# A change to a kernel

A Trainium2 kernel in raw Bass. Each change is traced through the code before it is run; then its result is given, and at the end why.

## The inputs

From the reference program:

~~~python
D_MODEL = 1024
BATCH = 1
SEQ = 512
DEPTH = 1
HEAD_DIM = D_MODEL // 16
RET_HEADS = 8
NSA_HEADS = 8
NSA_KV_GROUPS = 2
HEADS_PER_GROUP = NSA_HEADS // NSA_KV_GROUPS
RET_WIDTH = RET_HEADS * HEAD_DIM
NSA_WIDTH = NSA_HEADS * HEAD_DIM
MIX_WIDTH = RET_WIDTH + NSA_WIDTH
KV_WIDTH = NSA_KV_GROUPS * HEAD_DIM
RET_CHUNK = 128
RET_ROPE_BASE = 10000.0
NSA_ROPE_BASE = 500000.0
ROPE_DIM = HEAD_DIM // 4
CMP_BLOCK = 32
CMP_STRIDE = 16
CMP_HIDDEN = 256
SLC_BLOCK = 64
SLC_TOPK = 16
WINDOW = 512
NSA_QBLK = 64
NEG = -1e30
BIG = 1e9
EPS = 1e-6
SPLITS = (RET_WIDTH, RET_WIDTH, RET_WIDTH, RET_WIDTH, NSA_WIDTH, 6 * KV_WIDTH, 3 * NSA_HEADS, NSA_WIDTH)
PROJ_WIDTH = sum(SPLITS)
MEM_LEN = 256
CONV_CH = 512
CONV_GROUPS = 8
CONV_WIDTH = 3
MOBA_HEADS = 8
MOBA_HEAD_DIM = 64
MOBA_WIDTH = MOBA_HEADS * MOBA_HEAD_DIM
MOBA_BLOCK = 256
MOBA_TOPK = 3
MOBA_QCHUNK = 16
MEM_HEADS = 4
MEM_HEAD_DIM = 128
MEM_WIDTH = MEM_HEADS * MEM_HEAD_DIM
N_BRANCH = 3
IN_COLS = sum(IN_SPLITS)
def setup_inputs(seed=0):
    out = dict(first_inputs(seed))
    for name, value in second_inputs(seed + 1).items():
        if name != "x":
            out[name + "_2"] = value
    return out
def setup_inputs(seed=0):
    import zlib
    import numpy as np
    out = dict(_drawn_inputs(seed))
    spreads = {}
    factors = {'g_post': 2.691,
     'cmp_pe_k': 8.0,
     'cmp_pe_v': 6.545,
     'g_mix_2': 3.185,
     'b_gate_2': 8.0,
     'conv_b_2': 26.444,
     'moba_q_gain_2': 32.975,
     'moba_k_gain_2': 32.206,
     'g_mem_2': 8.0,
     'memq_gain_2': 8.0,
     'memk_gain_2': 8.0,
     'g_ffn_2': 16.209,
     'ffn_conv_b_2': 22.848}
    for name, (base, spread) in spreads.items():
        noise = np.random.default_rng([zlib.crc32(name.encode()), seed]).standard_normal(out[name].shape)
        drawn = base * np.exp(spread * noise) if base else spread * noise
        out[name] = __import__('jax').numpy.asarray(drawn.astype(out[name].dtype))
    for name, factor in factors.items():
        out[name] = (out[name] * factor).astype(out[name].dtype)
    return out
~~~

## The kernel

This version passes the check below. Parts that the changes do not touch are left out, as marked.

~~~python
from contextlib import ExitStack
import numpy as np
import concourse.bass as bass
from concourse import mybir
ALU = mybir.AluOpType
ACT = mybir.ActivationFunctionType
F32 = mybir.dt.float32
F32R = mybir.dt.float32r
BF16 = mybir.dt.bfloat16
I32 = mybir.dt.int32
AX_X = mybir.AxisListType.X
P = 128
S = 512
D = 1024
NT = S // P
H = 8
DH = 64
# ... lines 18 to 31 left out
C_ID = C_TRI + P
# ... lines 33 to 43 left out
    pair = lambda v: np.tile(v, 2)[:, None]
# ... lines 45 to 49 left out
    return np.ascontiguousarray(np.concatenate(parts, axis=1))
# ... lines 51 to 79 left out
        self.beats, self.steps, self.units, self.src = [], [], [], []
# ... lines 81 to 90 left out
    def step(self, start, mid=False, **s):
        s["k"], s["place"] = len(self.steps), (start, bool(mid))
        self.steps.append(s)
        self.beats[start]["mid" if mid else "steps"].append(s["k"])
        return s["k"]
# ... lines 96 to 102 left out
def spread(pl, todo, b, mid, last, last_mid, also=()):
# ... lines 104 to 106 left out
        b, mid = (b, 0) if mid else (b + 1, 1)
# ... lines 108 to 119 left out
def make_plan():
    pl = Plan()
    step, beats = pl.step, pl.beats
    b0 = {}
    for name, c0, n in PANELS1:
        b0[name] = pl.panel(name, "A", c0, [("w_in", 512 * i, c0, n) for i in range(2)], base=[0, 4], n=n)
# ... lines 126 to 131 left out
    def nop(b, mid=True):
        step(b, mid=mid, kind="nop")
# ... lines 134 to 150 left out
    todo = [dict(kind="cmp", j=t) for t in range(NT)]
# ... lines 152 to 154 left out
    for name in ("RQ", "RK"):
        for j in range(NT):
            b = b0[name] + 4 + j
            also[b + 1, 1] = dict(kind="tr", to=name.lower(), j=j, nb=4, beat=b)
    spread(pl, todo, b0["RQ"] + 1, 0, b0["NG"] + 2, 0, also)
    nop(b0["NG"] + 3)
    nop(b0["NG"] + 3, 0)
# ... lines 162 to 185 stand in the diff
    nop(wo[0] + 10)
    nop(wo[0] + 10, 0)
    mk = pl.panel("MK", "A", 0, [("w_mem", 512 * i, 0, 512) for i in range(2)], tiles=2, base=[0, 4])
    mv = pl.panel("MV", "A", 1, [("w_mem", 512 * i, 512, 512) for i in range(2)], tiles=2, base=[0, 4])
    w4 = wo[1] + 4
    def j1(j):
        return dict(kind="j1", j=j, beat=w4 + j)
    def j2(j):
        return dict(kind="j2", j=j, which=0)
    def th(j, half):
        return dict(kind="trh", src="x", j=j, half=half, kt=8 + 4 * half)
    def qn(j):
        return dict(kind="qn", src="MK", j=j, nh=MH, beat=mk + 2 + j)
    def tr(j):
        return dict(kind="tr", to="mk", j=j, nb=4, beat=mk + 2 + j)
    idle = dict(kind="nop")
    at, mid = w4, False
    for s in (j1(0), idle, j1(1), j2(0), j1(2), j2(1), j1(3), th(0, 0), th(0, 1), j2(2), th(1, 0), th(1, 1), j2(3),
              th(2, 0), th(2, 1), th(3, 0), th(3, 1), qn(0), tr(0), qn(1), tr(1), idle, idle):
        step(at, mid=mid, **s)
        at, mid = (at, False) if mid else (at + 1, True)
# ... lines 207 to 225 left out
    todo = []
# ... lines 227 to 231 left out
    at = g0["conv", 0] + 6
    spread(pl, todo, e0["CC"] + 1, 0, at, 0)
    todo = [dict(kind="trh", src="ymoba", j=t, kt=0) for t in range(NT)] + [dict(kind="nop")] * 2
    assert at < g0["conv", 0] + 8
    at = g0["mem", 0]
    while todo:
        step(at, **todo.pop(0))
        at += 1
    w2 = [pl.panel("WY", "A", c, [("w_o", 512 * i, 512 * c, 512) for i in range(2)], base=[4, 8], c=c)
          for c in range(2)]
    w4 = w2[1] + 4
    def th2(j):
# ... lines 244 to 251 stand in the diff
        act, ch, n = (4, 8)[g % 2], sum(FFN_GROUPS[:g]), FFN_GROUPS[g] * P
        if FFN_GROUPS[g] == 4:
            for name, c0 in (("UA", 0), ("UB", DFF)):
                pl.panel(name, "B", 0, [("w_up", 512 * i, c0 + ch * P, n) for i in range(2)], base=[12, 0], ch=ch,
# ... lines 256 to 281 left out
def has(s, phase):
    kind = s["kind"]
    return phase in {
        "nop": (), "tr": ("turn", "take"), "gp": ("turn", "take"), "trh": ("turn", "take"), "cmv": ("rows",),
        "hid": ("scores", "probs", "turn", "take"), "kct": ("turn", "take"), "gates": ("probs",),
        "cmp": ("scores", "rows", "probs", "turn", "take", "values", "out"),
# ... lines 288 to 294 stand in the diff
    pl.count = {}
    for phase in ("scores", "rows", "probs", "norm", "turn", "values", "out"):
        n, at = 0, []
        for s in pl.steps:
            n += has(s, phase)
            at.append(n)
        pl.count[phase] = at
    for who in ("act", "dve"):
        n, at = 0, []
# ... lines 304 to 307 left out
    n, at = 0, []
# ... lines 309 to 360 left out
def build(nc, t_in, out):
    pl = make_plan()
    beats, steps, units, count = pl.beats, pl.steps, pl.units, pl.count
    NU = len(units)
    with ExitStack() as ctx:
# ... lines 366 to 375 left out
        a_lo = sb("a_lo", [P, 16, S], F32R)
        arena = sb("arena", [P, 84 * 256])
# ... lines 378 to 387 left out
        ident = cst[:, C_ID:C_ID + P]
        tri = cst[:, C_TRI:C_TRI + P]
        cmpb = cst[:, C_CMPB:C_CMPB + NT * 32].rearrange("p (t n) -> p t n", t=NT)
        def view(start, size, pat=None, **kw):
            v = kib(arena, start, size)
            return v.rearrange(pat, **kw) if pat else v
# ... lines 394 to 398 left out
        tmp = view(80, 4, "p (s n) -> p s n", s=2)
# ... lines 400 to 407 left out
        rk = view(32, 8, "p (t n) -> p t n", t=NT)
        rv = view(40, 8, "p (t n) -> p t n", t=NT)
        att = view(48, 8, "p (t n) -> p t n", t=NT)
# ... lines 411 to 413 left out
        src = view(64, 4, "p (s n) -> p s n", s=2)
# ... lines 415 to 417 left out
        vbd = view(76, 2, "p (g r n) -> p g r n", g=2, r=4)
        kcT = arena[:, 78 * 256:78 * 256 + 128].rearrange("p (g e n) -> p g e n", g=2, e=2)
        kcr = arena[:, 78 * 256 + 128:78 * 256 + 256]
        sg = view(0, 8, "p (t n) -> p t n", t=NT)
# ... lines 422 to 428 stand in the diff
        kmT = view(72, 4, "p (h n) -> p h n", h=MH)
        vm = view(48, 4, "p (t n) -> p t n", t=2)
        qT = view(16, 8, "p (b n) -> p b n", b=4)
        kT = view(24, 8, "p (b n) -> p b n", b=4)
# ... lines 433 to 438 left out
        x2 = view(32, 16, "p (t d) -> p t d", t=NT)
# ... lines 440 to 442 left out
        CI = {}
        at = 0
# ... lines 445 to 452 left out
        st8 = small[:, 0:8]
# ... lines 454 to 456 left out
        gvar = small[:, 24:56].rearrange("p (t n) -> p t n", t=NT)
# ... lines 458 to 462 left out
        norm = small[:, 128:142]
# ... lines 464 to 466 left out
        pj = [ps(f"pj{i}") for i in range(4)]
        sc = [ps(f"sc{i}") for i in range(2)]
        pt = ps("pt")
# ... lines 470 to 479 left out
        high_taken = sem("high_taken")
# ... lines 481 to 492 left out
        turned = sem("turned")
        values_ready = sem("values_ready")
        rows_ready = sem("rows_ready")
        probs_ready = sem("probs_ready")
        taken_act = sem("taken_act")
        taken_dve = sem("taken_dve")
        normed = sem("normed")
# ... lines 500 to 505 left out
        pair_act = sem("pair_act")
        chain_dve = sem("chain_dve")
        chain_act = sem("chain_act")
        pair_n = {}
# ... lines 510 to 516 left out
        def wait_evac(eng, b):
            if beats[b]["evac"] == "act":
                eng.wait_ge(evac_act, beats[b]["evac_n"])
            else:
                eng.wait_ge(evac_dve, beats[b]["evac_n"])
        def wait_taken(eng, k):
            if has(steps[k], "norm"):
                eng.wait_ge(normed, count["norm"][k])
            elif steps[k]["kind"] == "sm":
# ... lines 526 to 533 stand in the diff
        def wait_region(eng, kt, upto):
            for b in reversed(beats[:upto + 1]):
                if any(a == kt for a, _ in b["kts"]):
                    wait_beat(eng, b["b"])
# ... lines 538 to 555 left out
        def wait_activations(pe, b):
            if b["b"] < NT:
                pe.wait_ge(h_taken, 2 * b["j"] + 2)
            for kind in ("step", "beat"):
                found = [w[2] for a, _ in b["kts"] for w in writers.get(a, []) if w[0] < b["b"] and w[1] == kind and
                         (kind == "beat" or b["form"] == "B" or w[3] == b["j"])]
                if found and max(found) > waited.get(kind, -1):
# ... lines 563 to 573 left out
        with nc.Block() as block:
            @block.sync
            def _(sp):
                n = 0
                which = consts_in
                def load(dst, s):
                    nonlocal n
                    n += 16
                    sp.dma_start(dst, s).then_inc(which, 16)
# ... lines 583 to 588 left out
                sp.dma_start(crow, t_in["c"].broadcast_to([P, D])).then_inc(crow_in, 16)
# ... lines 590 to 618 left out
                for j in range(NT):
                    b = [b for b in beats if b["name"] == "DN" and b["final"] and b["c"] == 1 and b["j"] == j][0]
                    wait_evac(sp, b["b"])
                    sp.dma_start(out.rearrange("a (t p) d -> p (a t) d", p=P)[:, j], x2[:, j]).then_inc(out_saved, 16)
                sp.wait_ge(out_saved, 16 * NT)
            @block.gpsimd
            def _(pool):
                def low(s, n):
                    for half in range(2):
                        pool.wait_ge(hi_ready, n + half - 1)
                        z = slice(2 * half, 2 * half + 2)
                        nc.gpsimd.tensor_tensor(w_lo[:, s, z].rearrange("p k n -> p (k n)"),
                                                raw[:, s, 1024 * half:1024 * half + 1024],
                                                w_hi[:, s, z].rearrange("p k n -> p (k n)").bitcast(F32),
                                                ALU.subtract).then_inc(lo_ready, 1)
                low(0, 2)
                for n in range(2 * NT):
                    j, half = divmod(n, 2)
                    pool.wait_ge(stage_high, n + 1)
                    kt, q = slice(4 * half, 4 * half + 4), slice(P * j, P * j + P)
                    nc.gpsimd.tensor_tensor(a_lo[:, kt, q], stage[:, n % 4], a_hi[:, kt, q].bitcast(F32),
                                            ALU.subtract).then_inc(h_taken, 1)
# ... lines 641 to 647 left out
            def _(pe):
                for n in range(2 * NT):
                    j, half = divmod(n, 2)
                    pe.wait_ge(ready_act, j + 3)
                    for q in range(4):
                        mm = pe.transpose(xbank[n][:, P * q:P * q + P],
                                          x0[:, j, 512 * half + P * q:512 * half + P * q + P], ident)
                    mm.then_inc(ready_pe, 1)
                def projection(b):
                    if b["unit_first"]:
# ... lines 658 to 664 stand in the diff
                    dst = pj[b["bank"]][:, 0:n] if b["form"] == "A" else pj[b["bank"]][:]
                    last = len(b["kts"]) - 1
                    for i, (a, q) in enumerate(b["kts"]):
                        if i == (last + 1) // 2:
                            for k in b["mid"]:
                                step(k)
# ... lines 671 to 678 left out
                        for z, (x, y) in enumerate(((0, 0), (0, 1), (1, 0))):
                            mm = pe.matmul(dst, st[x], mv[y], start=b["first"] and i == 0 and z == 0,
                                           stop=b["last"] and i == last and z == 2)
                    mm.then_inc(beat_done, 1)
                bank_user = {}
                def wait_score_bank(k):
                    n = score_bank(steps[k])
                    p = bank_user.get(n)
                    if p is not None:
                        if steps[p]["kind"] == "trh":
                            wait_taken(pe, p)
                        elif has(steps[p], "probs"):
                            pe.wait_ge(probs_ready, count["probs"][p])
                        else:
                            pe.wait_ge(rows_ready, count["rows"][p])
# ... lines 694 to 705 left out
                def ready_inputs(k):
# ... lines 707 to 709 left out
                    wait_taken(pe, max(p for p in range(k) if steps[p].get("to") == to))
# ... lines 711 to 714 left out
                def scores(k):
# ... lines 716 to 720 left out
                    if s["kind"] == "hid":
                        pe.wait_ge(rows_ready, count["rows"][pl.cmv])
                        pe.wait_ge(w1_in, 32)
                        for v in range(2):
                            for m in range(2):
                                o = (2 * v + m) * 64
                                for q in range(16):
                                    mm = pe.matmul(dst[:, o:o + 64], w1[:, v, q, P * m:P * m + P],
                                                   cmv[:, v, q].rearrange("p g n -> p (g n)"),
                                                   start=q == 0, stop=q == 15)
                    elif s["kind"] == "cmp":
                        ready_inputs(k)
                        for c in range(H // 2):
                            mm = pe.matmul(dst[:, 64 * c:64 * c + 64], nqT[:, c, P * s["j"]:P * s["j"] + P],
                                           kcT[:, c // 2].rearrange("p e n -> p (e n)"), start=True, stop=True)
                    elif s["kind"] == "ret":
# ... lines 737 to 739 left out
                        for c in range(4):
                            mm = pe.matmul(dst[:, P * c:P * c + P], rkT[p, c, q], rqT[p, c, q], start=True,
                                           stop=True)
                    else:
                        ready_inputs(k)
                        for h, t, o in s["segs"]:
                            p, q, kk, _ = heads(s, h)
                            n = MEM if s["fam"] == "mem" else P * (t + 1)
                            mm = pe.matmul(dst[:, o:o + n], q[p, P * t:P * t + P], kk[p, 0:n], start=True,
                                           stop=s["fam"] == "mem")
                            if s["fam"] != "mem":
                                mm = pe.matmul(dst[:, o + n - P:o + n], idb[:], maskb[:], start=False, stop=True)
                    mm.then_inc(scores_ready, 1)
                def turn(k):
                    s = steps[k]
# ... lines 755 to 765 stand in the diff
                        pe.wait_ge(ready_dve, DVE_X)
                        for q in range(4):
                            mm = pe.matmul(pt[:, P * q:P * q + P], gate[:, 4 * s["c"] + q], ident, start=True,
                                           stop=True)
                    elif kind == "tr":
                        for p in range(k - 1, k - 4, -1):
                            if steps[p]["kind"] == "qn" and steps[p]["beat"] == s["beat"]:
                                wait_taken(pe, p)
                        wait_evac(pe, s["beat"])
                        t = rk[:, s["j"]] if s["to"] == "rk" else src[:, s["slot"]]
                        for q in range(s["nb"]):
                            mm = pe.transpose(pt[:, P * q:P * q + P], t[:, P * q:P * q + P], ident)
# ... lines 778 to 785 stand in the diff
                        elif s["src"] in ("mem", "x", "x2"):
                            p = max(p for p in range(k) if steps[p]["kind"] in ("mnorm", "j2") and
                                    steps[p]["j"] == s["j"])
                            wait_taken(pe, p)
                        else:
# ... lines 791 to 797 stand in the diff
                        hk = probT[:, k % 2].rearrange("p (m n) -> p m n", m=8)
                        hv = prob[:, k % 2].rearrange("p (m g n) -> p m g n", m=2, g=2)
                        for m in range(2):
                            pe.matmul(pt[0:64, 0:DH], hk[:, m], w2s[:, 0, m], start=m == 0, stop=m == 1)
                        for g in range(2):
                            for m in range(2):
                                mm = pe.matmul(pt[:, 64 + DH * g:64 + DH * g + DH], hv[:, m, g], w2s[:, 1, m],
                                               start=m == 0, stop=m == 1)
                    elif kind == "kct":
                        wait_taken(pe, k - 1)
                        mm = pe.transpose(pt[:, 0:64], kcr[0:64, :], ident[0:64, 0:64])
                    elif kind == "cmp":
                        pe.wait_ge(probs_ready, count["probs"][k])
                        for g in range(2):
                            mm = pe.transpose(pt[:, P * g:P * g + P], prob[:, k % 2, P * g:P * g + P], ident)
                    elif kind == "ret":
                        e = DH * s["half"]
                        for c in range(4):
                            z = slice(P * c + e, P * c + e + DH)
                            mm = pe.matmul(pt[e:e + DH, DH * c:DH * c + DH], rk[:, s["j"], z], rv[:, s["j"], z],
                                           start=True, stop=True)
                    else:
                        pe.wait_ge(probs_ready, count["probs"][k])
                        b = 0
                        for h, t, o in s["segs"]:
                            for jb in range(2 if s["fam"] == "mem" else t + 1):
                                mm = pe.transpose(pt[:, P * b:P * b + P],
                                                  prob[:, k % 2, o + P * jb:o + P * jb + P], ident)
                                b += 1
                    mm.then_inc(turned, 1)
                def values(k):
# ... lines 829 to 837 left out
                    if s["kind"] == "ret":
                        pe.wait_ge(rows_ready, count["rows"][k])
                        if s["j"]:
                            wait_taken(pe, max(p for p in range(k) if steps[p]["kind"] == "ret" and
# ... lines 842 to 866 left out
                    mm.then_inc(values_ready, 1)
                def step(k):
                    scores(k)
                    if k >= 3:
                        values(k - 3)
                    if k >= 2:
                        turn(k - 2)
# ... lines 874 to 878 left out
            def _(act):
                marks = {}
                def link(ins):
                    marks["c"] = marks.get("c", 0) + 1
                    ins.then_inc(chain_act, 1)
                    act.wait_ge(chain_act, marks["c"])
                def done(ins, s, key):
                    marks[key] = marks.get(key, 0) + 1
                    ins.then_inc(s, 1)
                    act.wait_ge(s, marks[key])
# ... lines 889 to 911 left out
                for n in range(2 * NT):
                    j, half = divmod(n, 2)
# ... lines 914 to 918 left out
                def probs(k):
# ... lines 920 to 923 left out
                    if kind == "sm":
                        act.wait_ge(rows_ready, count["rows"][k])
                        wait_probs_slot(act, k)
                        for i, (h, t, o) in enumerate(s["segs"]):
                            n = MEM if s["fam"] == "mem" else P * (t + 1)
                            ins = A(prob[:, k % 2, o:o + n], sc[k % 2][:, o:o + n], ACT.Exp,
                                    bias=nmax[:, k % 4, i:i + 1], accum_out=rsum[:, k % 4, i:i + 1])
                        done(ins, probs_ready, "p")
                    elif kind == "cmp":
                        act.wait_ge(rows_ready, count["rows"][k])
                        done(A(prob[:, k % 2, 0:256], prob[:, k % 2, 0:256], ACT.Exp), probs_ready, "p")
                    elif kind == "hid":
# ... lines 936 to 939 left out
                        link(A(hv[:, 0], sv[:, 0].unsqueeze(2).broadcast_to([P, 2, 4, 32]), ACT.Silu))
                        done(A(hv[:, 1], sv[:, 1].unsqueeze(2).broadcast_to([P, 2, 4, 32]), ACT.Silu),
                             probs_ready, "p")
                    elif kind == "gates":
                        wait_evac(act, max(b["b"] for b in beats if b["name"] == "N2"))
# ... lines 945 to 952 stand in the diff
                            t = memr[:, s["j"]]
                        elif kind == "j1":
                            wait_evac(act, s["beat"])
                            t = yo[:, s["j"]]
                        elif s["which"] == 0:
                            wait_taken(act, max(p for p in range(k) if steps[p]["kind"] == "j1" and
                                                steps[p]["j"] == s["j"]))
                            t = x1[:, s["j"]]
                        else:
                            wait_evac(act, s["beat"])
                            t = x2[:, s["j"]]
                        rms = norm[:, s["norm"]:s["norm"] + 1]
# ... lines 965 to 967 left out
                    elif kind == "qn":
                        act.wait_ge(rows_ready, count["rows"][k])
                        n, w = s["nh"], S // s["nh"]
                        done(A(qsd[:, s["slot"], 0:n], qss[:, s["slot"], 0:n], ACT.Sqrt, bias=CI["eps"],
                               scale=1.0 / w), probs_ready, "p")
                def take(k):
                    s = steps[k]
                    if s["kind"] not in ("sm", "trh"):
                        return
                    act.wait_ge(turned, count["turn"][k])
# ... lines 978 to 984 stand in the diff
                    probs(k)
                    if k >= 2:
                        take(k - 2)
                        s = steps[k - 2]
                        if s["kind"] == "tr" and s["to"] == "n1" and s["j"] == NT - 1:
                            wait_taken(act, k - 2)
                            for l in range(2):
                                for g in range(2):
                                    act.dma_start(cblk[DH * l:DH * l + DH, :, g, 0:S - l],
                                                  kvT[DH * g:DH * g + DH, :, l:S]).then_inc(gather_in, 16)
                last_nsa = max(s["k"] for s in steps if s.get("fam") == "nsa")
                for b in beats:
# ... lines 997 to 1008 left out
                    if b["last"]:
                        j = b["j"]
                        if name in ("NG", "RG"):
                            wait_beat(act, b["b"])
                            if name == "NG":
# ... lines 1014 to 1020 stand in the diff
                                 evac_act, "e")
                        elif name in ("MV", "V"):
                            wait_beat(act, b["b"])
                            done(A((vm if name == "MV" else vmo)[:, j], pj[b["bank"]][:], ACT.Copy), evac_act, "e")
                        elif name in ("MK", "Q", "K", "QM"):
                            s = pl.src_of_beat[b["b"]]
                            wait_beat(act, b["b"])
                            if s["slot_prev"] is not None:
                                act.wait_ge(turned, count["turn"][s["slot_prev"]])
# ... lines 1030 to 1035 left out
                        elif name == "G":
# ... lines 1037 to 1040 left out
                            done(A(tg[:, j], pj[b["bank"]][:], ACT.Tanh,
                                   bias=CI["b_gate"][:, 8 * b["gi"] + 4 * b["c"] + j:][:, 0:1], scale=0.5),
# ... lines 1043 to 1065 left out
                    if name == "WO" and b["last"] and b["c"] == 0 and b["j"] == 0:
                        wait_evac(act, max(q["b"] for q in beats if q["name"] == "RG"))
                        act.dma_start(x1, t_in["x"].rearrange("a (t p) d -> p (a t) d", p=P)).then_inc(xres_in, 16)
                    if name == "MV" and b["last"] and b["j"] == 1:
                        p = max(s["k"] for s in steps if s["kind"] == "j1")
                        wait_taken(act, p)
                        act.dma_start(x1_dram.rearrange("(t p) d -> p t d", p=P), x1).then_inc(x1_saved, 16)
                    if name == "B" and b["i"] == 1 and b["c"] == 0 and b["j"] == 3:
                        p = max(s["k"] for s in steps if s["kind"] == "sm")
                        act.wait_ge(out_taken, count["out"][p])
                        act.dma_start(x2, x1_dram.rearrange("(t p) d -> p t d", p=P)).then_inc(x1_back, 16)
            @block.vector
            def _(dve):
                V = nc.vector
                marks = {}
                def link(ins):
                    marks["c"] = marks.get("c", 0) + 1
                    ins.then_inc(chain_dve, 1)
                    dve.wait_ge(chain_dve, marks["c"])
                def done(ins, s, key):
                    marks[key] = marks.get(key, 0) + 1
                    ins.then_inc(s, 1)
                    dve.wait_ge(s, marks[key])
# ... lines 1089 to 1161 left out
                def h3(ap, w):
                    return ap.rearrange("p (h d) -> p h d", d=w)
                def src_slot(b):
                    s = pl.src_of_beat[b["b"]]
                    if s["slot_prev"] is not None:
                        dve.wait_ge(turned, count["turn"][s["slot_prev"]])
                    return src[:, s["slot"]], s["slot"]
                def evacuate(b):
# ... lines 1170 to 1175 left out
                    def e(ins):
                        done(ins, evac_dve, "e")
# ... lines 1178 to 1197 left out
                    elif name == "RQ":
                        t, _ = src_slot(b)
                        e(rotate(h3(t, DH), h3(bank[:], DH), H, DH, 32, cr, sr))
                    elif name == "RK":
                        e(rotate(h3(rk[:, j], DH), h3(bank[:], DH), H, DH, 32, cr, sr))
                    elif name == "RV":
                        e(V.tensor_tensor(h3(rv[:, j], DH), h3(bank[:], DH),
# ... lines 1205 to 1221 stand in the diff
                    elif name == "CB":
                        w = [CI["conv_w"][:, 4 * i + j:4 * i + j + 1] for i in range(3)]
                        t = tmp[:, 0]
                        link(V.tensor_scalar(t, ucv[:, j], w[2], CI["conv_b"][:, j:j + 1], ALU.mult, ALU.add))
                        link(V.scalar_tensor_tensor(t[:, 1:], ucv[:, j, 0:S - 1], w[1], t[:, 1:], ALU.mult, ALU.add))
# ... lines 1227 to 1249 left out
                    elif name == "UA":
# ... lines 1251 to 1254 left out
                        if prev:
                            dve.wait_ge(pair_act, pair_n[prev[-1]["b"]])
# ... lines 1257 to 1259 left out
                    elif name == "UB":
                        jj = b["act_kt"] - b["act"]
                        ua = [q for q in beats[:b["b"]] if q["name"] == "UA" and q["last"] and q["j"] == jj][-1]
                        dve.wait_ge(pair_act, pair_n[ua["b"]])
# ... lines 1264 to 1269 left out
                def rows(k):
# ... lines 1271 to 1297 left out
                        done(V.tensor_tensor(pret[:, s["nth"] % 4].rearrange("p (h n) -> p h n", h=4),
                                             sc[k % 2][:].rearrange("p (h n) -> p h n", h=4),
                                             tri.unsqueeze(1).broadcast_to([P, 4, P]), ALU.mult), rows_ready, "s")
                    elif kind == "cmv":
# ... lines 1302 to 1310 left out
                        done(ins, rows_ready, "s")
                    elif kind == "qn":
                        wait_evac(dve, s["beat"])
                        done(V.reduce_sum(qss[:, s["slot"], 0:s["nh"]], h3(tmp[:, s["slot"]], S // s["nh"]),
                                          axis=AX_X), rows_ready, "s")
# ... lines 1316 to 1325 stand in the diff
                        return
                    dve.wait_ge(values_ready, count["values"][k])
                    kind = s["kind"]
                    if kind == "cmp":
# ... lines 1330 to 1342 left out
                    else:
                        n = len(s["segs"])
                        link(V.reciprocal(ri[:, 0:n], rsum[:, k % 4, 0:n]))
                        for i, (h, t, o) in enumerate(s["segs"]):
# ... lines 1347 to 1358 left out
                            else:
                                m = pl.src_mem[t]
                                if m["slot_prev"] is not None:
                                    dve.wait_ge(turned, count["turn"][m["slot_prev"]])
# ... lines 1363 to 1365 left out
                def take(k):
# ... lines 1367 to 1370 left out
                    def f(ins):
                        done(ins, taken_dve, "t")
                    if has(s, "turn"):
                        dve.wait_ge(turned, count["turn"][k])
# ... lines 1375 to 1378 left out
                    elif kind == "tr":
# ... lines 1380 to 1391 left out
                        elif to == "Q":
                            f(V.tensor_scalar(qT[:, :, q], p4, CI["gq"], DH ** -0.5, ALU.mult, ALU.mult))
                        elif to == "K":
                            f(V.tensor_scalar(kT[:, :, q], p4, CI["gk"], None, ALU.mult))
                        else:
                            f(V.tensor_scalar(qmT[:, :, q], p4, CI["gmq"], MDH ** -0.5, ALU.mult, ALU.mult))
# ... lines 1398 to 1404 stand in the diff
                        link(V.tensor_copy(kcr[0:64, 0:DH], pt[0:64, 0:DH]))
                        link(rotate(k3, pt[0:64, 0:DH].unsqueeze(1), 1, DH, 8, rope_c[0:64, 4, NF_RET:NF],
                                    rope_s[0:64, 4, NF_RET:NF]))
                        link(V.tensor_copy(kcr[0:64, DH:2 * DH], kcr[0:64, 0:DH]))
# ... lines 1409 to 1419 left out
                    elif kind == "ret":
# ... lines 1421 to 1425 left out
                        else:
                            link(V.tensor_tensor(d, Rst[e, s["j"] % 2], new, ALU.add))
                            f(V.tensor_tensor(d, d, decay, ALU.mult))
                def normalise(k):
                    s = steps[k]
                    if not has(s, "norm"):
# ... lines 1432 to 1438 stand in the diff
                        m = memr[:, s["j"]]
                        done(V.scalar_tensor_tensor(m, m, rms, g_mem_row, ALU.mult, ALU.mult), normed, "n")
                    elif kind == "j1":
                        rms = norm[:, s["norm"]:s["norm"] + 1]
# ... lines 1443 to 1446 left out
                        link(V.scalar_tensor_tensor(y, y, rms, gp[:], ALU.mult, ALU.mult))
                        done(V.tensor_tensor(x1[:, s["j"]], x1[:, s["j"]], y, ALU.add), normed, "n")
                    elif kind == "j2":
                        rms = norm[:, s["norm"]:s["norm"] + 1]
# ... lines 1451 to 1460 stand in the diff
                        t = h3(src[:, s["slot"]], S // n)
                        link(V.reciprocal(qri[:, 0:n], qsd[:, s["slot"], 0:n]))
                        done(V.tensor_tensor(t, t, qri[:, 0:n].unsqueeze(2).broadcast_to([P, n, S // n]), ALU.mult), normed, "n")
                def step(k):
                    if k >= 1:
                        normalise(k - 1)
                    if k >= 2 and steps[k - 2]["kind"] == "cmp":
                        dve.wait_ge(probs_ready, count["probs"][k - 2])
                        link(V.reduce_sum((rs8, rs8_odd)[k % 2],
                                          prob[:, k % 2, 0:256].rearrange("p (h n) -> p h n", h=H), axis=AX_X))
                    rows(k)
                    if k >= 3:
                        outputs(k - 3)
                    if k >= 2:
                        take(k - 2)
# ... lines 1476 to 1517 left out
~~~

## The check

Each version is built for the chip and then run in the instruction-level simulator with its race detector on. The run must end, and the outputs must be finite and agree with the reference within bounds. A version can fail by a data race, a semaphore race, a deadlock, NaN or inf, wrong values, a read of memory that it has not written, or a refusal by the build. The simulator fills memory that was never written with NaN and refuses most reads of bytes that still belong to an earlier tile.

## Change 1, to the kernel above

~~~diff
--- before.py
+++ after.py
@@ -162,24 +162,27 @@
     ng, rg = b0["NG"] + 4, b0["RG"]
     for i in range(NT):
         step(ng + i, mid=True, kind="ret", j=i // 2, half=i % 2)
-        step(ng + i, kind="trh", src="att", j=i, kt=12, beat=ng + i)
-    for i, g in enumerate((0, 1, None, 2)):
-        step(rg + i, mid=True, kind="ret", j=2 + i // 2, half=i % 2)
-        step(rg + i, **(dict(kind="nop") if g is None else dict(kind="gn", j=g)))
-    nop(rg + 4)
-    nop(rg + 4, 0)
-    nop(rg + 5)
-    step(rg + 5, kind="gn", j=3)
+        step(ng + i, kind="trh", src="att", j=i, kt=12, beat=ng + i, flip=0)
+    nth = NT
+    for i, mid, kinds in ((0, 1, ("ret",)), (0, 0, (0,)), (1, 1, ("ret",)), (1, 0, ("ret", 1)), (2, 1, ("ret",)),
+                          (2, 0, (2,)), (3, 1, ("nop", "nop")), (3, 0, (3,)), (4, 1, ("nop",))):
+        for kind in kinds:
+            if kind == "ret":
+                step(rg + i, mid=bool(mid), kind="ret", j=nth // 2, half=nth % 2)
+                nth += 1
+            elif kind == "nop":
+                nop(rg + i, mid)
+            else:
+                step(rg + i, mid=bool(mid), kind="gn", j=kind)
     wo = [pl.panel("WO", "A", c, [("w_out", 512 * i, 512 * c, 512) for i in (1, 0)], base=[12, 8], c=c)
           for c in range(2)]
     for j in range(NT):
-        step(wo[0] + j, mid=True, kind="trh", src="ret", j=j, kt=8, beat=b0["RG"] + 4 + j)
-        nop(wo[0] + j, 0)
-    nop(wo[0] + 4)
+        step(wo[0] + j, kind="trh", src="ret", j=j, kt=8, beat=b0["RG"] + 4 + j)
+        nop(wo[0] + j + 1)
+    nop(wo[0] + 4, 0)
     for j in range(2):
-        step(wo[0] + 4 + j, kind="mnorm", j=j)
-        nop(wo[0] + 5 + j)
-    nop(wo[0] + 6, 0)
+        step(wo[0] + 5 + j, mid=True, kind="mnorm", j=j)
+        nop(wo[0] + 5 + j, 0)
     for i in range(2):
         for half in range(2):
             step(wo[0] + 8 + i, mid=half == 0, kind="trh", src="mem", j=i, half=half, kt=4 * half)
@@ -244,8 +247,8 @@
         return [dict(kind="trh", src="x2", j=j, half=half, kt=(12, 0)[half]) for half in range(2)]
     def n2(j):
         return [dict(kind="j2", j=j, which=1, beat=w4 + j)]
-    for at, mid, todo in ((0, 0, n2(0)), (1, 1, [idle]), (1, 0, n2(1)), (2, 1, th2(0)), (2, 0, n2(2)),
-                          (3, 1, th2(1)), (3, 0, n2(3) + th2(2) + th2(3) + [idle] * 2)):
+    for at, mid, todo in ((0, 0, n2(0)), (1, 0, n2(1)), (2, 0, th2(0)[:1] + n2(2)),
+                          (3, 0, n2(3) + th2(0)[1:] + th2(1) + th2(2) + th2(3) + [idle] * 2)):
         for s in todo:
             step(w4 + at, mid=bool(mid), **s)
     def up(g):
@@ -288,7 +291,7 @@
         "sm": ("scores", "rows", "probs", "turn", "take", "values", "out"),
         "ret": ("scores", "rows", "turn", "take", "values", "out") if s.get("j") != 3 else
         ("scores", "rows", "values", "out"),
-        "gn": ("rows", "probs"), "mnorm": ("probs", "norm"), "j1": ("probs", "norm"), "j2": ("probs", "norm"),
+        "gn": ("rows", "probs", "norm"), "mnorm": ("probs", "norm"), "j1": ("probs", "norm"), "j2": ("probs", "norm"),
         "qn": ("rows", "probs", "norm"),
     }[kind]
 def finish_plan(pl):
@@ -422,7 +425,7 @@
         yo = view(16, 16, "p (t d) -> p t d", t=NT)
         x1 = view(0, 16, "p (t d) -> p t d", t=NT)
         memr = view(40, 8, "p (t d) -> p t d", t=2)
-        xn = view(56, 8, "p (s d) -> p s d", s=2)
+        xn = [view(a, 4) for a in (56, 60, 64, 72)]
         dump = view(68, 4)
         g_mem_row = view(76, 4)
         g_row = view(52, 4)
@@ -526,8 +529,12 @@
                 eng.wait_ge(taken_act, count["take_act"][k])
             else:
                 eng.wait_ge(taken_dve, count["take_dve"][k])
+        def in_pt(s):
+            return has(s, "turn") and (s["kind"] != "trh" or s["src"] in ("ymem", "ymoba"))
+        def turn_bank(s):
+            return pt if in_pt(s) else sc[score_bank(s)]
         def score_bank(s):
-            return (s["k"] + (s["kind"] == "trh")) % 2
+            return (s["k"] + s.get("flip", s["kind"] == "trh")) % 2
         def wait_probs_slot(eng, k):
             if k >= 2 and steps[k - 2]["kind"] in ("sm", "cmp", "hid"):
                 eng.wait_ge(turned, count["turn"][k - 2])
@@ -658,7 +665,10 @@
                         pe.wait_ge(lo_ready, 2 * b["u"] + 1)
                     if b["first"]:
                         if b["bank_prev"] is not None:
-                            wait_evac(pe, b["bank_prev"])
+                            if beats[b["bank_prev"]]["name"] in ("NG", "RG"):
+                                pe.wait_ge(pair_act, pair_n[b["bank_prev"]])
+                            else:
+                                wait_evac(pe, b["bank_prev"])
                     wait_activations(pe, b)
                     s = b["u"] % 2
                     n = b["n"]
@@ -755,11 +765,11 @@
                     if not has(s, "turn"):
                         return
                     kind = s["kind"]
-                    if kind == "trh":
+                    if not in_pt(s):
                         wait_score_bank(k)
                     else:
                         for p in range(k - 1, -1, -1):
-                            if has(steps[p], "turn") and steps[p]["kind"] != "trh":
+                            if in_pt(steps[p]):
                                 wait_taken(pe, p)
                                 break
                     if kind == "gp":
@@ -778,8 +788,8 @@
                     elif kind == "trh":
                         t = {"att": lambda: att[:, s["j"]], "ret": lambda: rk[:, s["j"]],
                              "mem": lambda: memr[:, s["j"], 512 * s["half"]:],
-                             "x": lambda: xn[:, s["j"] % 2, 512 * s["half"]:],
-                             "x2": lambda: xn[:, s["j"] % 2, 512 * s["half"]:],
+                             "x": lambda: xn[s["j"] % 2][:, 512 * s["half"]:],
+                             "x2": lambda: xn[s["j"]][:, 512 * s["half"]:],
                              "ymem": lambda: src[:, s["slot"]], "ymoba": lambda: ymo[:, s["j"]]}[s["src"]]()
                         if s["src"] in ("att", "ret"):
                             wait_evac(pe, s["beat"])
@@ -791,7 +801,7 @@
                             p = max(p for p in range(k) if steps[p]["kind"] == "sm")
                             pe.wait_ge(out_taken, count["out"][p])
                         for q in range(4):
-                            mm = pe.transpose(sc[score_bank(s)][:, P * q:P * q + P], t[:, P * q:P * q + P], ident)
+                            mm = pe.transpose(turn_bank(s)[:, P * q:P * q + P], t[:, P * q:P * q + P], ident)
                     elif kind == "hid":
                         pe.wait_ge(probs_ready, count["probs"][k])
                         pe.wait_ge(params_in, 16 * N_PARAM)
@@ -945,8 +955,9 @@
                         done(A(glog[:], glog[:], ACT.Tanh, scale=0.5), probs_ready, "p")
                     elif kind == "gn":
                         act.wait_ge(rows_ready, count["rows"][k])
-                        done(A(gvar[:, s["j"]], gvar[:, s["j"]], ACT.Sqrt, bias=CI["epsg"], scale=1.0 / DH),
-                             probs_ready, "p")
+                        if s["j"] >= 2:
+                            wait_taken(act, [q["k"] for q in steps if q["kind"] == "gn"][s["j"] - 2])
+                        done(A(tmp[:, s["j"] % 2], rk[:, s["j"]], ACT.Square), probs_ready, "p")
                     elif kind in ("mnorm", "j1", "j2"):
                         if kind == "mnorm":
                             act.wait_ge(mem_in, 16)
@@ -978,7 +989,7 @@
                     if s["kind"] == "trh":
                         wait_region(act, s["kt"], s["in_beat"] - s["mid"])
                         done(A(a_hi[:, s["kt"]:s["kt"] + 4, P * s["j"]:P * s["j"] + P],
-                               sc[score_bank(s)][:].rearrange("p (b n) -> p b n", b=4), ACT.Copy), high_taken, "h")
+                               turn_bank(s)[:].rearrange("p (b n) -> p b n", b=4), ACT.Copy), high_taken, "h")
                         return
                     done(A(probT[:, k % 2], pt[:], ACT.Copy), taken_act, "t")
                 def step(k):
@@ -1014,7 +1025,10 @@
                                 act.wait_ge(values_ready, count["values"][last_nsa])
                             else:
                                 wait_evac(act, b["b"] - 8)
-                            done(A(sg[:, j], pj[b["bank"]][:], ACT.Tanh, scale=0.5), pair_act, "pair")
+                                if j == 0:
+                                    wait_taken(act, max(s["k"] for s in steps if s["kind"] == "gn"))
+                                    link(A(gvar, gvar, ACT.Sqrt, bias=CI["epsg"], scale=1.0 / DH))
+                            done(A(sg[:, j], pj[b["bank"]][:], ACT.Silu), pair_act, "pair")
                         elif name == "WO":
                             wait_beat(act, b["b"])
                             done(A(yo[:, j, 512 * b["c"]:512 * b["c"] + 512], pj[b["bank"]][:], ACT.Copy),
@@ -1205,17 +1219,13 @@
                                           cst[:, C_VSC:C_VSC + H].unsqueeze(2).broadcast_to([P, H, DH]), ALU.mult))
                     elif name == "NG":
                         dve.wait_ge(pair_act, pair_n[b["b"]])
-                        link(V.scalar_tensor_tensor(tmp[:, 0], sg[:, j], 1.0, bank[:], ALU.add, ALU.mult))
-                        e(V.scalar_tensor_tensor(att[:, j], tmp[:, 0], 0.25, att[:, j], ALU.mult, ALU.mult))
+                        e(V.scalar_tensor_tensor(att[:, j], sg[:, j], 0.5, att[:, j], ALU.mult, ALU.mult))
                     elif name == "RG":
                         dve.wait_ge(pair_act, pair_n[b["b"]])
-                        p = [s["k"] for s in steps if s["kind"] == "gn" and s["j"] == j][0]
-                        dve.wait_ge(probs_ready, count["probs"][p])
                         link(V.reciprocal(rs8, gvar[:, j]))
                         link(V.tensor_tensor(h3(rk[:, j], DH), h3(rk[:, j], DH),
                                              rs8.unsqueeze(2).broadcast_to([P, H, DH]), ALU.mult))
-                        link(V.scalar_tensor_tensor(tmp[:, 0], sg[:, j], 1.0, bank[:], ALU.add, ALU.mult))
-                        e(V.scalar_tensor_tensor(rk[:, j], tmp[:, 0], 0.5, rk[:, j], ALU.mult, ALU.mult))
+                        e(V.tensor_tensor(rk[:, j], sg[:, j], rk[:, j], ALU.mult))
                     elif name == "CX":
                         wait_evac(dve, b["b"] - 8)
                         e(V.tensor_tensor(ucv[:, j], ucv[:, j], bank[:], ALU.mult))
@@ -1316,10 +1326,9 @@
                     elif kind == "gn":
                         t = h3(rk[:, s["j"]], DH)
                         link(V.reduce_sum(st8, t, axis=AX_X))
-                        link(V.tensor_scalar(st8, st8, 1.0 / DH, None, ALU.mult))
-                        link(V.tensor_tensor(t, t, st8.unsqueeze(2).broadcast_to([P, H, DH]), ALU.subtract))
-                        link(V.tensor_tensor(h3(tmp[:, 0], DH), t, t, ALU.mult))
-                        done(V.reduce_sum(gvar[:, s["j"]], h3(tmp[:, 0], DH), axis=AX_X), rows_ready, "s")
+                        link(V.tensor_scalar(st8, st8, -1.0 / DH, None, ALU.mult))
+                        done(V.tensor_tensor(t, t, st8.unsqueeze(2).broadcast_to([P, H, DH]), ALU.add), rows_ready,
+                             "s")
                 def outputs(k):
                     s = steps[k]
                     if not has(s, "out"):
@@ -1398,7 +1407,7 @@
                     elif kind == "trh":
                         kt = slice(s["kt"], s["kt"] + 4)
                         dve.wait_ge(high_taken, count["high"][k])
-                        f(V.tensor_tensor(a_lo[:, kt, q], sc[score_bank(s)][:].rearrange("p (b n) -> p b n", b=4),
+                        f(V.tensor_tensor(a_lo[:, kt, q], turn_bank(s)[:].rearrange("p (b n) -> p b n", b=4),
                                           a_hi[:, kt, q].bitcast(F32), ALU.subtract))
                     elif kind == "hid":
                         k3 = kcr[0:64, 0:DH].unsqueeze(1)
@@ -1432,7 +1441,9 @@
                         return
                     kind = s["kind"]
                     dve.wait_ge(probs_ready, count["probs"][k])
-                    if kind == "mnorm":
+                    if kind == "gn":
+                        done(V.reduce_sum(gvar[:, s["j"]], h3(tmp[:, s["j"] % 2], DH), axis=AX_X), normed, "n")
+                    elif kind == "mnorm":
                         rms = norm[:, s["norm"]:s["norm"] + 1]
                         link(V.reciprocal(rms, rms))
                         dve.wait_ge(gmem_in, 16)
@@ -1451,10 +1462,10 @@
                         link(V.reciprocal(rms, rms))
                         if s["j"] == 0:
                             dve.wait_ge(grow_in, 16 * (s["which"] + 1))
-                        if s["j"] >= 2:
+                        if s["j"] >= 2 and not s["which"]:
                             p = max(p for p in range(k) if steps[p]["kind"] == "trh" and steps[p]["j"] == s["j"] - 2)
                             dve.wait_ge(turned, count["turn"][p])
-                        done(V.scalar_tensor_tensor(xn[:, s["j"] % 2], (x1, x2)[s["which"]][:, s["j"]], rms,
+                        done(V.scalar_tensor_tensor(xn[s["j"] if s["which"] else s["j"] % 2], (x1, x2)[s["which"]][:, s["j"]], rms,
                                                  g_row, ALU.mult, ALU.mult), normed, "n")
                     elif kind == "qn":
                         n = s["nh"]
~~~

### Trace

1. Hunks in order.
   - Plan: `ret`/`gn` steps around RG re-laid; att `trh` gets `flip=0`; ret `trh` and `mnorm` move by half a beat.
   - `n2`/`th2` steps re-laid.
   - `gn` gains phase `norm` (semaphore `normed`).
   - `xn` becomes four views at KiB 56, 60, 64, 72.
   - `in_pt`, `turn_bank`, `score_bank`: ymem/ymoba transposes move from `sc` to `pt`.
   - `bank_prev` of NG/RG waits `pair_act` instead of the evacuation.
   - `turn`, both `take`s and the transposes follow `turn_bank`; the `xn` readers follow the list.
   - ACT `gn`: Square into `tmp[:, j % 2]`; one Sqrt over `gvar` at RG j=0; Silu into `sg`.
   - DVE NG/RG evacuations lose the PSUM read; `gn` rows shortened, its sum moved to `normalise`; the `xn` slot wait is dropped for x2.

2. Schedule, numbering from NG: 0 ret j0h0, 1 trh0, 2 ret j0h1, 3 trh1, 4 ret j1h0, 5 trh2, 6 ret j1h1, 7 trh3, 8 ret j2h0, 9 gn0, 10 ret j2h1, 11 ret j3h0, 12 gn1, 13 ret j3h1, 14 gn2, 15 and 16 nop, 17 gn3, 18 nop. Is each `gn` after both outputs of its tile? DVE runs `rows(k)` before `outputs(k - 3)`. Tile 0 outputs land at steps 3 and 5, gn0 at 9. Tile 1: 7 and 9, gn1 at 12. Tile 2: 11 and 13, gn2 at 14. Tile 3: 14 and 16, gn3 at 17. All are on the DVE, with waits through `done`/`link`. The two nops give gn3 exactly the room it needs.

3. State chain: `values(11)` on PE step 14 waits the take of 8 (DVE step 10); `values(13)` at step 16 waits the take of 10 (step 12). `pret` slots: nth 6 (step 11) reuses the slot of step 4, whose outputs finish on DVE step 7; nth 7 (step 13) reuses step 6's, finished at 9. Nothing overlaps.

4. Banks of `flip=0`: ret steps sit on one parity and att transposes on the other, so `score_bank` gives trh 1, 3, 5, 7 the bank that ret 0, 2, 4, 6 do not use. `wait_score_bank` calls the same `score_bank`, and waits `wait_taken` of the previous trh. Step 11 (ret, odd) shares that bank and waits trh 7's take, DVE step 9. ACT and DVE reads of one such bank are ordered by `dve.wait_ge(high_taken, ...)`.

5. Ring over `gn`: ACT `probs(9)` waits rows 9; DVE step 10 `normalise(9)` waits probs 9. gn2 on ACT waits `normed` of gn0 (DVE step 10), gn3 waits gn1 (step 13). `wait_taken` picks `normed` because `has(s, "norm")` is now true, and `count["norm"]` includes `gn`. DVE `take(7)` at step 9 needs ACT's `take(7)`, which follows `probs(9)`, which needs only `rows(9)`, placed before the take. No cycle.

6. ACT at RG j=0, beat rg+4, waits `normed` of gn3. DVE issues it in step 18, the nop at rg+4 mid. Could DVE sit in evacuation of rg+4, waiting `pair_act`, first? That depends on mid steps preceding the evacuation in the DVE loop, whose lines are left out. `wait_region(..., s["in_beat"] - s["mid"])` treats a mid step as running before its beat ends, and j1 with `beat=w4 + j` is placed non-mid at its own beat, consistent with mid, evacuate, steps. The printed lines show no cycle.

7. Bytes of `tmp`: 4 KiB holds two slots of 512 fp32, each equal to one `rk[:, j]`. First ACT writes follow `rows_ready`, after earlier DVE uses. NG and RG no longer touch `tmp`, and no other final beat lies in rg..rg+3. DVE reads it back after `probs_ready`; slots 0 and 1 are rewritten only after `normed` of j-2. Whether the ret outputs use `tmp` is in left-out lines.

8. Arithmetic: old NG factor (tanh(x/2)+1)·x·0.25 equals 0.5·silu(x); the new line has 0.5·Silu. Old RG factor 0.5·(1+tanh)·x equals silu(x). The mean is negated then added; variance is sum/64 plus epsg under Sqrt, over all 32 `gvar` columns, each written by gn0–gn3. `link` closes the Sqrt before the Silu increments `pair_act`, on which DVE waits before `reciprocal(rs8, gvar[:, j])`. Silu is already in use in `hid`.

9. Is releasing a `pj` bank at `pair_act` early enough to race? The DVE evacuations no longer name `bank` for NG or RG, so Silu on ACT is the only reader; its completion increments `pair_act`. `sg[:, j]` reuse by RG is still held by `wait_evac(act, b["b"] - 8)`. The release holds.

10. `pt` sharing: a ymem/ymoba trh now waits `wait_taken` of the last `in_pt` step: `taken_act` for sm, `taken_dve` otherwise. The next `pt` user does the same with the trh, whose DVE read comes after ACT's. PE `turn(k+1)` runs at step k+3, the DVE take of k at step k+2, so no mutual wait arises. The Trainium skill's PSUM page counts even two simultaneous reads in one bank and quadrant as a collision; `high_taken` keeps ACT and DVE apart here.

11. ret transposes at wo: t0..t3 at wo..wo+3 non-mid, two steps later in beats wo+1..wo+4. Unit two of WO reads kt 8 for tile j at beat wo+4+j. t3 lands at wo+4, read at wo+7; t0 lands at wo+1, read at wo+4. `wait_region` for t3 with upto wo+3 finds no beat that reads kt 8. It adds no wait.

12. `xn` at 64 and 72 aliases `src` and `kmT`. Are their readers finished? `xn[2]` is written after ACT's Square of x2 tile 2, which waited for WY beat w4+2, so PE is past `src` and `kmT`. `xn[3]` follows w4+3. The four slots make the dropped x2 slot wait unnecessary; half 0 of tile 0 goes before n2(2) but after n2(0), and `wait_taken` picks that j2. kt 12 and 0 are outside WY's kt 4–11. Each view is 1024 fp32, matching `[:, 512 * half:]`. The remaining arena views are left out.

13. Weighing: no printed fault was found. The riskiest new access is ACT's in-place Sqrt on `gvar` and its wait for gn3; `wait_taken(act, max(...gn...))`, with the nop at rg+4 mid to issue it, closes that. Next is `xn[2]`/`xn[3]` over old tiles, closed by the evacuation waits. The residual doubt is in loop and view lines left out. A pass is forecast.

Verdict before the run: it passes the check (chance of passing: 82 in 100).

### Result

The version passed the check.

## Why change 1 passed

A near version failed with a data race:

~~~text
RaceCondition: Single-core race (core 0)
WRITE(arena) without proper synchronization with prior op READ(arena) which is PE instruction #4036, but this WRITE is only synchronized with PE instructions through #4035.
Prior Instruction I-5196 :  PE Matmult wait:S[normed]>=29 out=[dt.float32@sc1_set:[[512, 128], [1, 128]]] in=[dt.float32@cst_set+184:[[448, 128], [1, 128]], dt.float32@arena_set+14848:[[21504, 128], [1, 128]]] start_tensor_calc=True stop_tensor_calc=True is_transpose=True tile_size=(128, 128) tile_position=(0, 0) 
[cut]
~~~

From that version to this one:

~~~diff
--- before.py
+++ after.py
@@ -426,5 +426,5 @@
         x1 = view(0, 16, "p (t d) -> p t d", t=NT)
         memr = view(40, 8, "p (t d) -> p t d", t=2)
-        xn = view(56, 8, "p (s d) -> p s d", s=2)
+        xn = [view(a, 4) for a in (56, 60, 64, 72)]
         dump = view(68, 4)
         g_mem_row = view(76, 4)
@@ -789,6 +789,6 @@
                         t = {"att": lambda: att[:, s["j"]], "ret": lambda: rk[:, s["j"]],
                              "mem": lambda: memr[:, s["j"], 512 * s["half"]:],
-                             "x": lambda: xn[:, s["j"] % 2, 512 * s["half"]:],
-                             "x2": lambda: xn[:, s["j"] % 2, 512 * s["half"]:],
+                             "x": lambda: xn[s["j"] % 2][:, 512 * s["half"]:],
+                             "x2": lambda: xn[s["j"]][:, 512 * s["half"]:],
                              "ymem": lambda: src[:, s["slot"]], "ymoba": lambda: ymo[:, s["j"]]}[s["src"]]()
                         if s["src"] in ("att", "ret"):
@@ -1463,8 +1463,8 @@
                         if s["j"] == 0:
                             dve.wait_ge(grow_in, 16 * (s["which"] + 1))
-                        if s["j"] >= 2:
+                        if s["j"] >= 2 and not s["which"]:
                             p = max(p for p in range(k) if steps[p]["kind"] == "trh" and steps[p]["j"] == s["j"] - 2)
                             dve.wait_ge(turned, count["turn"][p])
-                        done(V.scalar_tensor_tensor(xn[:, s["j"] % 2], (x1, x2)[s["which"]][:, s["j"]], rms,
+                        done(V.scalar_tensor_tensor(xn[s["j"] if s["which"] else s["j"] % 2], (x1, x2)[s["which"]][:, s["j"]], rms,
                                                  g_row, ALU.mult, ALU.mult), normed, "n")
                     elif kind == "qn":
~~~

The easiest place to break was the reuse of `xn`. The plan issues `th2(0)[:1] + n2(2)`, then `n2(3) + th2(0)[1:]`, so tile 2 is normalised before tile 0's second half is transposed.

The near version kept two slots (`s["j"] % 2`). Its wait took `max(p for p in range(k) ...)`, which for tile 2 finds only tile 0's half 0.

The message fits: the PE transpose reads `arena_set+14848`, which is 58·256: the view at 56 KiB plus 512 fp32, the start of half 1 in slot 0. The write is ordered only through PE #4035, one short. The writer is not named; it is likely tile 2's `scalar_tensor_tensor`. Tile 3's wait would likewise find no x2 transpose of tile 1 (not run).

The old plan placed both halves of `th2(0)` before `n2(2)`, and `th2(1)` before `n2(3)`, so the same wait covered them.

Here `xn = [view(a, 4) for a in (56, 60, 64, 72)]` gives each x2 tile its own 4 KiB, so no x2 tile overwrites another. The old `src` and `kmT` bytes are protected by `wait_evac(act, s["beat"])`, then `probs_ready`. The rule comes from the code and the message: for the reused `xn` slots here, a wait must cover every earlier reader.

On a chip. No chip run of this version is shown, and a pass in the simulator leaves that open.

The trace in hindsight. Step 12 decided it: four slots remove the reuse, and the evacuation waits cover `src` and `kmT`. It noted that half 0 precedes n2(2), but not that the old `max` wait would have stopped at half 0. Recounted: gn at 9, 12, 14 and 17 follow outputs ending at 5, 9, 13 and 16; the WY kt range is 4 to 11; each view holds 1024 fp32. Step 6 rested on left-out loop lines, step 3 partly on the cut condition of the `values` wait, step 7 on left-out beats and outputs, and step 12 on unprinted views. In the simulator the pass settles those doubts. Step 13 ranked the Sqrt on `gvar` above the `xn` views, where the near version broke.

To carry over. When a change splits or reorders the steps that read a rotated buffer, check that a wait chosen as the latest earlier reader still finds the last reader of the old contents, or that each tile has its own slot.
